# A change to a kernel

A Trainium2 kernel in raw Bass. Each change is traced through the code before it is run; then its result is given, and at the end why.

## The inputs

From the reference program:

~~~python
D_MODEL = 1024
BATCH = 1
SEQ = 256
DEPTH = 2
N_MIXERS = 2
N_MLA_LAYERS = (DEPTH + 1) // 2
N_DIFF_LAYERS = DEPTH // 2
MLA_NOPE = 128
MLA_ROPE = 64
MLA_V = 128
MLA_HEADS = D_MODEL // MLA_V
MLA_Q_LORA = 384
MLA_KV_LORA = 256
MLA_ROPE_THETA = 10000.0
DIFF_HEAD_DIM = 64
DIFF_HEADS = D_MODEL // (2 * DIFF_HEAD_DIM)
DIFF_ROT_DIM = DIFF_HEAD_DIM // 4
ROPE_THETA = 500000.0
D_FF = 4 * D_MODEL
Q_BLOCK = 128
DEEPNORM_ALPHA = (2 * DEPTH) ** 0.25
DEEPNORM_BETA = (8 * DEPTH) ** -0.25
LN_EPS = 1e-5
RMS_EPS = 1e-6
N_MEM = 256
D_MIX = D_MODEL
XA_HEADS = 4
XA_HEAD_DIM = D_MODEL // 16
D_XA = XA_HEADS * XA_HEAD_DIM
D_TOK = D_MIX - D_XA
CONV_WIDTH = 3
ML_HEADS = 4
ML_HEAD_DIM = D_TOK // ML_HEADS
ML_CHUNK = 64
QK_CONV_WIDTH = 4
D_FF_2 = 256 * int(math.ceil(8 * D_MODEL / 3 / 256))
DEEPNORM_ALPHA_2 = (2.0 * DEPTH) ** 0.25
DEEPNORM_BETA_2 = (8.0 * DEPTH) ** -0.25
N_CONV_LAYERS = (DEPTH + 1) // 2
N_MLSTM_LAYERS = DEPTH // 2
D_IN_CONV = 3 * D_TOK + D_XA
def setup_inputs(seed=0):
    out = dict(first_inputs(seed))
    for name, value in second_inputs(seed + 1).items():
        if name != "x":
            out[name + "_2"] = value
    return out
def setup_inputs(seed=0):
    import zlib
    import numpy as np
    out = dict(_drawn_inputs(seed))
    spreads = {}
    factors = {'mla_q_norm': 8.0,
     'mla_kv_norm': 8.0,
     'diff_lambda_q1': 2.986,
     'diff_lambda_q2': 8.0,
     'diff_subln': 8.0,
     'head_norm_g_2': 8.0}
    for name, (base, spread) in spreads.items():
        noise = np.random.default_rng([zlib.crc32(name.encode()), seed]).standard_normal(out[name].shape)
        drawn = base * np.exp(spread * noise) if base else spread * noise
        out[name] = __import__('jax').numpy.asarray(drawn.astype(out[name].dtype))
    for name, factor in factors.items():
        out[name] = (out[name] * factor).astype(out[name].dtype)
    return out
~~~

## The kernel

This version passes the check below. Parts that the changes do not touch are left out, as marked.

~~~python
import math
from contextlib import ExitStack
import numpy as np
import concourse.bass as bass
from concourse import mybir
F32 = mybir.dt.float32
F32R = mybir.dt.float32r
I32 = mybir.dt.int32
ALU = mybir.AluOpType
ACT = mybir.ActivationFunctionType
AX = mybir.AxisListType
P = 128
SLOTS = 6
RING = 4
# ... lines 15 to 22 left out
        self.index, self.src, self.dims = index, src, dims
        self.slot, self.use = index % SLOTS, index // SLOTS + 1
# ... lines 25 to 27 left out
def build(nc, a, out):
    S, D = a["x"].shape[1:]
    TT = S // P
    KC = D // P
# ... lines 32 to 35 left out
    KVL = a["mla_kv_norm"].shape[1]
    ROPE = a["mla_w_dkv"].shape[2] - KVL
# ... lines 38 to 51 left out
    N_LN = 10
# ... lines 53 to 56 left out
    with ctx:
        def sb(name, shape, dt=F32):
            return ctx.enter_context(nc.sbuf_tensor(name, shape, dt))
        def sem(name):
            return ctx.enter_context(nc.semaphore(name))
# ... lines 62 to 66 left out
        xt2 = sb("xt2", [P, 2, KC, S], F32R)
# ... lines 68 to 70 left out
        xthi, xtlo = xt2[:, 0], xt2[:, 1]
# ... lines 72 to 93 left out
        ps = ctx.enter_context(nc.psum_tensor("ps", [P, 8, 512], F32))
        class Arena:
            def __init__(self, base=0):
                self.at = base
            def take(self, *shape):
# ... lines 99 to 105 left out
                return v.rearrange(f"p ({' '.join(names)}) -> p {' '.join(names)}",
                                   **{n_: s_ for n_, s_ in zip(names[1:], shape[1:])})
        def layer_norm_params(n):
            if n < 4:
                kind = ("mix", "ffn")[n % 2]
                return [a[f"ln_{kind}_{w}"][n // 2] for w in "gb"]
            return [a[f"ln_{w}_2"][(n - 4) // 3, (n - 4) % 3] for w in "gb"]
        rows = []
        rows.append(("q_norm", a["mla_q_norm"][0].rearrange("(c p) -> c p", p=P)))
        rows.append(("kv_norm", a["mla_kv_norm"][0].rearrange("(c p) -> c p", p=P)))
        rows.append(("subln", a["diff_subln"]))
        rows.append(("conv_w", a["conv_w_2"][0].rearrange("w (c p) -> (w c) p", p=P)))
        rows.append(("qk_conv_w", a["qk_conv_w_2"][0].rearrange("w (c p) -> (w c) p", p=P)))
        COL, row_dmas, at = {}, [], 0
        for name, src in rows:
            COL[name] = at
            n, done = src.shape[0], 0
            while done < n:
                k = min(n - done, P - at % P)
                row_dmas.append((at // P, at % P, src[done:done + k], k))
# ... lines 126 to 135 left out
        def units(srcs):
            got = []
            for src, dims in srcs:
                u = Unit(len(order), src, dims)
                filled[u.slot] += 16 * u.dmas
                u.loaded = filled[u.slot]
                order.append(u)
                got.append(u)
# ... lines 144 to 150 left out
        TAIL = 3
        class FFN:
            def __init__(self, k, up, gate, down):
                self.k, self.gated = k, gate is not None
                self.steps = up.shape[1] // (2 * P)
                cols = {"U": up, "G": gate}
                lag = 1 if self.gated else RING - 1
                self.seq = []
                for s in range(self.steps):
                    self.seq += [("G", s), ("U", s)] if self.gated else [("U", s)]
                    if lag <= s < self.steps - TAIL + lag:
                        self.seq.append(("D", s - lag))
                self.seq += [("D", s) for s in range(self.steps - TAIL, self.steps)]
                assert len(self.seq) == len(set(self.seq)) == self.steps * (3 if self.gated else 2)
                got = units([by_rows(down, D, 2)[s] if kind == "D" else
                             by_cols(cols[kind], [2 * P * s])[0] for kind, s in self.seq])
                self.unit = dict(zip(self.seq, got))
                self.head = got[:2]
                self.tail = got[-TAIL:]
# ... lines 170 to 179 left out
        def ffn(up, gate, down):
            ffns.append(FFN(len(ffns), up, gate, down))
        ffn(a["ffn_w_up"][0], None, a["ffn_w_down"][0])
        qkv = a["diff_w_qkv"][0].rearrange("(c p) n -> p c n", p=P)
        diff_u = units([(qkv[:, c:c + 2, g * D:(g + 1) * D], (2, D))
                        for g in range(2) for c in range(0, KC, 2)]
# ... lines 186 to 202 left out
        ml_u = units([([(0, DTOK, wmv[:, c:c + 2, 2 * DTOK:3 * DTOK]),
                        (DTOK, DTOK + 2 * MH, wmv[:, c:c + 2, 4 * DTOK:4 * DTOK + 2 * MH])],
                       (2, DTOK + 2 * MH)) for c in range(0, KC, 2)]
                     + by_cols(wm, [4 * DTOK + 2 * MH], DXA)
                     + by_cols(wm, [2 * P * (i + k * TC // 2) for i in range(TC // 2) for k in range(2)])
                     + [(wmv[:, c:c + 2, 3 * DTOK:4 * DTOK], (2, DTOK)) for c in range(0, KC, 2)]
# ... lines 209 to 213 left out
        w_done = [sem(f"w_done{s}") for s in range(SLOTS)]
# ... lines 215 to 219 left out
        def load(sp, u):
            if u.use > 1:
                sp.wait_ge(w_done[u.slot], u.use - 1)
            if type(u.src) is list:
                for lo, hi, src in u.src:
                    sp.dma_start(slot_view(raw, u)[:, :, lo:hi], src).then_inc(w_loaded[u.slot], 16)
            elif u.dmas == 1:
                sp.dma_start(slot_view(raw, u), u.src).then_inc(w_loaded[u.slot], 16)
            else:
                for c in range(u.dmas):
                    sp.dma_start(slot_view(raw, u)[:, c], u.src[:, c]).then_inc(w_loaded[u.slot], 16)
        def split_hi(act, u):
            act.wait_ge(w_loaded[u.slot], u.loaded)
            nc.scalar.activation(whi[:, u.slot, 0:u.size], raw[:, u.slot, 0:u.size],
                                 ACT.Copy).then_inc(w_hi[u.slot], 1)
# ... lines 235 to 239 left out
        def split_half(dve, u, k):
            dve.wait_ge(w_hi[u.slot], u.use)
            half = slice(k * u.size // 2, (k + 1) * u.size // 2)
# ... lines 243 to 245 left out
        def wait_split(pe, u):
            pe.wait_ge(w_lo[u.slot], 2 * u.use)
        def wait_done(eng, u):
            eng.wait_ge(w_done[u.slot], u.use)
        class Splitter:
            def __init__(self, eng, split):
                self.eng, self.split, self.n = eng, split, 0
            def to(self, i):
                while self.n <= min(i, len(order) - 1):
                    self.split(self.eng, order[self.n])
                    self.n += 1
            def after(self, u, ahead=AHEAD):
                self.to(u.index + ahead)
            def half(self, u, k):
                assert self.n == u.index
# ... lines 261 to 271 left out
        par_t = sem("par_t")
        par_c = sem("par_c")
        rope_ang = sem("rope_ang")
        rope_sin = sem("rope_sin")
        acc_bank = sem("acc_bank")
        ln_x = sem("ln_x")
        ln_t = sem("ln_t")
        x_hi = sem("x_hi")
        x_lo = sem("x_lo")
# ... lines 281 to 286 stand in the diff
        f_lo = sem("f_lo")
        out_done = sem("out_done")
        block = ctx.enter_context(nc.Block())
        class Chain:
            def __init__(self, eng, s):
                self.eng, self.s, self.n = eng, s, 0
            def __call__(self, ins):
                self.n += 1
                ins.then_inc(self.s, 1)
# ... lines 296 to 299 left out
        def rsqrt(link, y, v, k):
            t = nt[:, 0, 0:k]
            link(nc.vector.tensor_scalar(y.bitcast(I32), v.bitcast(I32), -0.5, RSQRT_SEED,
                                         ALU.mult, ALU.add))
            for _ in range(3):
# ... lines 305 to 307 left out
                link(nc.vector.scalar_tensor_tensor(out=y, in0=t, scalar=1.5, in1=y,
                                                    op0=ALU.add, op1=ALU.mult))
        def product(out_, w, xs, first, last):
            (wh, wlow), (xh, xl) = w, xs
            m = None
            for n, (p, q) in enumerate(((wh, xh), (wh, xl), (wlow, xh))):
                m = nc.tensor.matmul(out_, p, q, start=first and n == 0, stop=last and n == 2,
                                     skip_group_check=True)
            return m
        def w_parts(u, *ix):
            return tuple(slot_view(t, u)[(slice(None), *ix)] for t in (whi, wlo))
        def t_parts(pair, c, lo=0, n=S):
            return tuple(t[:, c, lo:lo + n] for t in pair)
        xt, yt = (xthi, xtlo), (ythi, ytlo)
        def columns_product(pe, u, c0, outs, act_pair=xt, width=P, off=0, kc=KC):
            for j, o in enumerate(outs):
                for c in range(kc):
# ... lines 325 to 330 stand in the diff
                            first and (c, k) == chunks[0], last and (c, k) == chunks[-1])
            return m
        def acc_piece(u, t, n, pair, chunk0, first, last):
            return rows_product(u, ps[:, 2 * t + n, :], t, [(chunk0 + c, c) for c in range(2)],
                                n * 512, n * 512 + 512, first, last, pair)
        def T(o, i, n=P):
            return nc.tensor.transpose(o, i, ident[0:i.shape[0], 0:i.shape[0]])
        def tchunk(c, lo=0, n=S):
            return ps[:, 4 + c // 2, (c % 2) * S + lo:(c % 2) * S + lo + n]
        def pair(t, b):
            return t[:, 2 * b:2 * b + 2, :].rearrange("p a b -> p (a b)")
        HC = KC // 2
# ... lines 343 to 350 left out
        def ln_turn(pe, n, t, h):
            if n >= 0:
                pe.wait_ge(ln_x, 4 * n + 2 * t + h + 1)
            for c in range(HC):
                k = h * HC + c
                m = T(ps[:, turn_bank(n, t, h), c * P:(c + 1) * P], x[:, t, k * P:(k + 1) * P])
            m.then_inc(ln_t, 1)
        def ln_high(act, n, t, h):
            act.wait_ge(ln_t, turned(n, t, h))
            nc.scalar.activation(half_x(xthi, t, h), turn_view(n, t, h), ACT.Copy).then_inc(x_hi, 1)
        def ln_low(dve, n, t, h):
            dve.wait_ge(x_hi, turned(n, t, h))
            nc.vector.tensor_tensor(half_x(xtlo, t, h), turn_view(n, t, h),
                                    half_x(xthi, t, h).bitcast(F32), ALU.subtract).then_inc(x_lo, 1)
        def wait_x(pe, n, t, h):
            pe.wait_ge(x_lo, turned(n, t, h))
        def ln_residual(dve, link, n, t, j, last_unit):
# ... lines 368 to 371 left out
            half = slice(j * 512, j * 512 + 512)
            link(nc.vector.scalar_tensor_tensor(
                out=res[:, t, half], in0=x[:, t, half], scalar=ALPHA,
                in1=ps[:, 2 * t + j, :], op0=ALU.mult, op1=ALU.add))
            link.mark(nc.vector.bn_stats(stats[:, 2 * t + j, :], res[:, t, half]))
        def ln_normal(dve, link, n, t):
# ... lines 378 to 383 left out
            link.mark(nc.vector.tensor_scalar(w, mv[:, t, 1:2], LN_EPS, -0.5, ALU.add, ALU.mult))
            dve.wait_ge(link.s, link.n - 1)
            link(nc.vector.tensor_scalar(y.bitcast(I32), v.bitcast(I32), -0.5, RSQRT_SEED,
                                         ALU.mult, ALU.add))
            for _ in range(3):
                link(nc.vector.scalar_tensor_tensor(out=k, in0=y, scalar=w, in1=y, op0=ALU.mult,
                                                    op1=ALU.mult))
                link(nc.vector.scalar_tensor_tensor(out=y, in0=k, scalar=1.5, in1=y,
                                                    op0=ALU.add, op1=ALU.mult))
            if t == 0:
                dve.wait_ge(gb_loaded, 32 * (n + 1))
            for h in range(2):
                half = slice(h * 512, h * 512 + 512)
                link(nc.vector.scalar_tensor_tensor(
                    out=res[:, t, half], in0=res[:, t, half], scalar=mv[:, t, 0:1],
                    in1=gb[:, 0, half], op0=ALU.subtract, op1=ALU.mult))
                nc.vector.scalar_tensor_tensor(
                    out=x[:, t, half], in0=res[:, t, half], scalar=y, in1=gb[:, 1, half],
                    op0=ALU.mult, op1=ALU.add).then_inc(ln_x, 1)
        def ln_gpsimd(pool, n):
            pool.wait_ge(ln_x, 4 * (n + 1))
            load_gb(pool, n + 1)
        def load_gb(pool, n):
# ... lines 407 to 431 stand in the diff
            ln_residual(dve, link, n, 0, 0, last_unit)
            ln_residual(dve, link, n, 0, 1, last_unit)
            ln_normal(dve, link, n, 0)
            ln_residual(dve, link, n, 1, 0, last_unit)
            if n < N_LN - 1:
                ln_low(dve, n, 0, 0)
                ln_low(dve, n, 0, 1)
            ln_residual(dve, link, n, 1, 1, last_unit)
            ln_normal(dve, link, n, 1)
            if n < N_LN - 1:
                ln_low(dve, n, 1, 0)
                ln_low(dve, n, 1, 1)
        def tail_scalar(act, n, split, upto):
            split.to(upto)
            for t in range(TT if n < N_LN - 1 else 0):
# ... lines 447 to 449 left out
        def head_tensor(pe, n, head, banks, between):
            k = HEAD_OF[n]
            every = [(c, c) for c in range(KC)]
            for t in range(TT):
                wait_x(pe, n, t, 0)
                for i, u in enumerate(head):
# ... lines 456 to 461 left out
                    elif t == 0:
                        rows_product(u, o, t, every[:6], 0, S, True, False)
                        ln_turn(pe, n, 1, 0)
# ... lines 465 to 467 left out
                    if t == 1:
                        m.then_inc(w_done[u.slot], 1)
                if t == 0:
                    m.then_inc(hd_made, 1)
                    ln_turn(pe, n, 1, 1)
# ... lines 473 to 479 left out
            m.then_inc(hd_turned, 1)
        def head_scalar(act, n, head, split):
            k = HEAD_OF[n]
            for t in range(TT):
                if t == 0:
                    act.wait_ge(hd_made, k + 1)
                else:
                    wait_done(act, head[1])
# ... lines 488 to 494 stand in the diff
            HEAD_OF[n_] = len(HEAD_OF)
        FFN_LN = (0, 2, 3, 5, 6, 8)
        def h_part(s, part):
# ... lines 498 to 522 stand in the diff
            for kind, s in body[1:]:
                if kind != "D":
                    up(kind, s)
                    continue
                u = f.unit[kind, s]
                wait_split(pe, u)
# ... lines 529 to 553 stand in the diff
                nc.scalar.activation(h_part(s, 0), f_view(1), ACT.Copy).then_inc(f_hi, 1)
                split.to(min(f.unit["U", s].index + 4, f.tail[0].index + 4))
# ... lines 556 to 581 stand in the diff
                self.name, self.heads, self.maps, self.causal, self.scale = \
                    name, heads, maps, causal, scale
                self.banks = banks or ((0, maps), (4, 5), (6, 7))
                self.depth = [len(b) for b in self.banks]
                self.width = 3 * P if causal else 4 * P
                self.rows = ((0, P), (P, 3 * P)) if causal else ((0, 2 * P), (2 * P, 4 * P))
                self.blocks = [(0, 0, 0), (1, 1, P), (1, 0, 2 * P)] if causal else \
                    [(0, 0, 0), (0, 1, P), (1, 0, 2 * P), (1, 1, 3 * P)]
                self.place = {(0, 0): 0, (1, 0): P, (1, 1): 2 * P} if causal else \
# ... lines 591 to 599 left out
                self.summed = sem(f"{name}_summed")
            def bank(self, kind, h):
                return self.banks[kind][h % self.depth[kind]]
            def s_bank(self, h, m):
                return ps[:, self.bank(0, h) + m, 0:self.width]
            def t_bank(self, h):
                return self.bank(1, h)
            def o_bank(self, h):
                return ps[:, self.bank(2, h), :]
# ... lines 609 to 613 left out
            def tensor_step(self, pe, i, score, result, read, count0=0):
# ... lines 615 to 620 left out
                if 0 <= h < self.heads:
# ... lines 622 to 624 left out
                    for q, k, c in self.blocks:
                        to = self.place[q, k]
                        last = T(ps[:, self.t_bank(h), to:to + P], self.p[:, h % 2, 0, c:c + P])
                    last.then_inc(self.turned, 1)
                h = i - 3
                if 0 <= h < self.heads:
# ... lines 631 to 633 left out
                    result(h, self.pt[:, h % 2, :], self.o_bank(h)).then_inc(self.summed, 1)
# ... lines 635 to 639 left out
            def vector_step(self, dve, link, i, normalise, read=None):
                if i < self.heads:
                    dve.wait_ge(self.scored, i + 1)
                    maps = ps[:, self.bank(0, i):self.bank(0, i) + self.maps, :]
                    if self.causal:
                        d = maps[:, :, 0:2 * P].rearrange("p m (a b) -> p m a b", b=P)
                        tri = masks[:, 0:1, :].rearrange("p (m a) b -> p m a b", m=1)
                        link(nc.vector.tensor_tensor(
                            d, d, tri.broadcast_to([P, self.maps, 2, P]), ALU.add))
                    top = self.m_at(i)[:, 0:2 * self.maps].rearrange("p (m t) -> p m t", t=2)
                    for t, (lo, hi) in enumerate(self.rows):
# ... lines 651 to 669 left out
            def scalar_step(self, act, i, read):
                if i < self.heads:
# ... lines 672 to 674 left out
                    for m in range(self.maps):
                        for t, (lo, hi) in enumerate(self.rows):
# ... lines 677 to 681 left out
                if 0 <= h < self.heads:
                    act.wait_ge(self.turned, h + 1)
                    if h >= 2:
                        act.wait_ge(self.summed, h - 1)
                    nc.scalar.activation(self.pt[:, h % 2, :], ps[:, self.t_bank(h), 0:self.width],
                                         ACT.Copy).then_inc(self.copied, 1)
                h = i - 3
                if 0 <= h < self.heads:
                    act.wait_ge(self.summed, h + 1)
                    read(h, self.o_bank(h))
        def scale_rows(link, h, p, r, rows_, done):
            for t, (lo, hi) in enumerate(rows_):
# ... lines 694 to 725 left out
        def mla_tensor(pe):
# ... lines 727 to 734 left out
            for group, bank0 in ((dq, 0), (dkv, 2)):
                for j, u in enumerate(group):
                    wait_split(pe, u)
                    for t in range(TT):
                        for c in range(4):
                            if c == 0 and bank0 == 0:
                                wait_x(pe, -1, t, j)
                            m = product(ps[:, bank0 + t, 0:u.dims[1]],
                                        t_parts(xt, 4 * j + c, t * P, P), w_parts(u, c),
                                        4 * j + c == 0, 4 * j + c == KC - 1)
                    m.then_inc(w_done[u.slot], 1)
# ... lines 746 to 752 left out
            for t in range(TT):
                for c in range(QC):
                    m = product(ps[:, t, :], t_parts(xt, c, t * P, P),
                                tuple(w.rearrange("p a b -> p (a b)") for w in w_parts(qp, c)),
                                c == 0, c == QC - 1)
            m.then_inc(w_done[qp.slot], 1)
            pe.wait_ge(par_c, 2)
            turn_latents(range(QC, LC), TT)
            for u, bank in ((qn0, 2), (qn1, 4)):
                wait_split(pe, u)
                for h in range(4):
                    for c in range(QC):
                        m = product(ps[:, bank + h // 2, (h % 2) * S:(h % 2) * S + S],
                                    w_parts(u, c, h), t_parts(xt, c), c == 0, c == QC - 1)
                m.then_inc(w_done[u.slot], 1)
# ... lines 768 to 770 left out
            for h in range(H1):
                if h == 4:
                    pe.wait_ge(m_copied, 2)
                bank = (6 if h < 4 else 2) + (h % 4) // 2
# ... lines 775 to 777 left out
            m.then_inc(w_done[kn.slot], 1)
            def values(t, n):
# ... lines 780 to 784 left out
                if (t, n) == (1, 1):
                    m.then_inc(w_done[v.slot], 1)
# ... lines 787 to 800 left out
            def score(h, banks):
                bank, = banks
# ... lines 803 to 811 left out
            def result(h, pt, o_):
# ... lines 813 to 815 left out
                nc.tensor.matmul(o_[:, 0:S], mla_v[:, 0, vs], pt[:, 0:S], start=True, stop=False,
                                 skip_group_check=True)
                return nc.tensor.matmul(o_[:, P:S], mla_v[:, 1, vs], pt[:, 2 * P:3 * P],
                                        start=False, stop=True, skip_group_check=True)
            def ready(k):
                pe.wait_ge(m_ylo, 2 * k + 2)
# ... lines 822 to 833 left out
        def y_hi(act, signal, c, src):
            nc.scalar.activation(ythi[:, c, :], src, ACT.Copy).then_inc(signal, 1)
# ... lines 836 to 839 left out
        def mla_scalar(act, link, split):
            dq, dkv, (qp, qn0, qn1, kn, v), o = mla_u[0:2], mla_u[2:4], mla_u[4:9], mla_u[9:]
            def latent_highs(chunks):
                for i in chunks:
                    act.wait_ge(m_turned, (1, 1, 2, 3, 3, 4)[i])
                    if i == LC - 1:
                        nc.scalar.activation(mla_kp, latent_bank(i), ACT.Copy).then_inc(m_hi, 1)
# ... lines 847 to 876 left out
            for j in range(2):
                for k in range(2):
                    r = slice(ROPE * k, ROPE * k + ROPE)
                    nc.scalar.activation(
                        mla_qp.rearrange("p (i k) s -> p i k s", k=2)[r, 2 * j:2 * j + 2, k, :],
                        ps[r, 6 + j, :].rearrange("p (i s) -> p i s", s=S),
                        ACT.Copy, scale=mla_att.scale).then_inc(m_copied, 1)
# ... lines 884 to 898 left out
        def mla_vector(dve, link, split):
# ... lines 900 to 922 left out
            for t in range(TT):
                link.mark(nc.vector.tensor_scalar(latent[:, t, QL:QL + KVL], ps[:, 2 + t, 0:KVL],
                                                  rs[:, 2 + t:3 + t], None, ALU.mult))
                src = ps[:, 2 + t, KVL:KVL + ROPE].rearrange("p (a b) -> p a b", a=1)
# ... lines 927 to 935 left out
            for t in range(TT):
                src = ps[:, t, :].rearrange("p (h e) -> p h e", e=ROPE)
# ... lines 938 to 970 left out
        def mem_scalar_t(act, b):
            act.wait_ge(mem_t, b + 1)
            nc.scalar.activation(pair(ythi, b), ps[:, 4 + b, :], ACT.Copy).then_inc(mem_hi, 1)
# ... lines 974 to 977 left out
        def mem_tensor(pe, i, j):
# ... lines 979 to 986 left out
            if j == 1:
                m.then_inc(w_done[u.slot], 1)
        def mem_scalar(act, i):
            wait_done(act, mem_u[i])
            nc.scalar.activation(kvm[:, i // 2, i % 2, :], ps[:, i % 2, :], ACT.Copy).then_inc(mem_c, 1)
# ... lines 992 to 1016 left out
        def diff_tensor(pe):
# ... lines 1018 to 1022 left out
            for t in range(TT):
                wait_x(pe, 1, t, 0)
                for j in range(2):
# ... lines 1026 to 1030 left out
                    if t == 1:
                        m.then_inc(w_done[q[j].slot], 1)
# ... lines 1033 to 1036 left out
            for j in range(2, 4):
# ... lines 1038 to 1042 left out
                m.then_inc(w_done[q[j].slot], 1)
# ... lines 1044 to 1046 left out
            def project_all(group, bank0, before_last):
                for j, u in enumerate(group):
# ... lines 1049 to 1054 left out
                    m.then_inc(w_done[u.slot], 1)
# ... lines 1056 to 1064 left out
            def values(g, t):
# ... lines 1066 to 1074 left out
                if t == 1:
                    m.then_inc(w_done[u.slot], 1)
# ... lines 1077 to 1088 left out
            def score(h, banks):
                if h < 2:
                    pe.wait_ge(d_tc, 6 + 2 * h)
                for q_, k_, lo in ((0, 0, 0), (1, 1, P), (1, 0, 2 * P)):
                    for m_, bank in enumerate(banks):
                        r = slice(DH * m_, DH * m_ + DH)
                        m = nc.tensor.matmul(bank[:, lo:lo + P], d_q[r, h, q_ * P:q_ * P + P],
                                             d_k[r, h, k_ * P:k_ * P + P], start=True, stop=True,
                                             skip_group_check=True)
                return m
            def result(h, pt, o_):
                pe.wait_ge(d_vc, h // 2 + 1)
                vs = slice(h * P, (h + 1) * P)
                nc.tensor.matmul(o_[:, 0:P], pt[:, 0:P], d_v[:, 0, vs], start=True, stop=True,
                                 skip_group_check=True)
# ... lines 1104 to 1124 left out
            def ready(k):
                pe.wait_ge(d_ylo, k + 1)
                if k == 0:
                    pe.wait_ge(mem_c, 3)
                if k == 3:
                    pe.wait_ge(mem_c, 4)
            tail_tensor(pe, 2, o, ready, lambda k: (xt, 2 * k), True)
        def diff_scalar(act, link, split):
# ... lines 1133 to 1140 left out
            for n, group in enumerate((q, k)):
# ... lines 1142 to 1149 left out
                for t in range(TT):
                    nc.scalar.activation(
                        d_toks[n][:, t, :], ps[:, 4 * n + 2 * t:4 * n + 2 * t + 2, :].rearrange(
                            "p a b -> p (a b)"), ACT.Copy).then_inc(d_copied, 1)
                split.after(group[-1], 4 + 2 * n)
            def value_copy(g):
                wait_done(act, v[g])
                nc.scalar.activation(
                    d_v[:, :, g * S:(g + 1) * S],
                    ps[:, g % 2, :].rearrange("p (t e) -> p t e", e=S), ACT.Copy).then_inc(d_vc, 1)
# ... lines 1160 to 1163 left out
            def read(h, o_):
# ... lines 1165 to 1170 left out
                nc.scalar.activation(
                    d_o[:, :, h * P:(h + 1) * P], o_[:, 0:2 * P].rearrange("p (t e) -> p t e", e=P),
                    ACT.Copy).then_inc(d_oc, 1)
# ... lines 1174 to 1192 left out
        def diff_vector(dve, link, split):
            q, k, v, o = (diff_u[4 * g:4 * g + 4] for g in range(4))
            for n, group in enumerate((q, k)):
# ... lines 1196 to 1201 left out
                for t in range(TT):
                    dve.wait_ge(d_copied, TT * n + t + 1)
                    tok = d_toks[n][:, t, :].rearrange("p (h e) -> p h e", e=DH)[:, :, 0:ROT]
                    src = d_src[:, t]
# ... lines 1206 to 1246 left out
        def cross(name, layer, xq, mem, ylo, count0, banks=None):
# ... lines 1248 to 1253 left out
            def score(h, banks):
                bank, = banks
                for t in range(TT):
                    m = nc.tensor.matmul(bank[:, t * S:(t + 1) * S],
                                         xq[rows_of(h), h // 2, t * P:(t + 1) * P],
                                         keys[rows_of(h), h // 2, :], start=True, stop=True,
                                         skip_group_check=True)
                return m
            def result(h, pt, o_):
                for t in range(TT):
                    m = nc.tensor.matmul(o_[rows_of(h), 0:S], vals[:, t, h * XD:(h + 1) * XD],
                                         pt[:, t * S:(t + 1) * S], start=t == 0, stop=t == TT - 1,
                                         skip_group_check=True)
                return m
            def read_hi(h, o_):
                nc.scalar.activation(ythi[rows_of(h), TC + h // 2, :], o_[rows_of(h), 0:S],
                                     ACT.Copy).then_inc(yhi, 1)
# ... lines 1271 to 1306 left out
        def conv_tensor(pe):
            o = conv_u[3 * TRI + 1:]
            def features(i, g):
# ... lines 1310 to 1313 left out
                columns_product(pe, u, 0, [ps[:, c_bank(g), j * S:(j + 1) * S] for j in range(2)]) \
                    .then_inc(w_done[u.slot], 1)
# ... lines 1316 to 1323 left out
            def ready(k):
                if k == 2:
                    pe.wait_ge(c_xlo, XH)
                else:
                    pe.wait_ge(c_ylo, (2, 4, 0, 6)[k])
            tail_tensor(pe, 5, o, ready, lambda k: (yt, 2 * C_WO[k]), True)
        def conv_scalar(act, link, split):
            def high(i):
                act.wait_ge(c_tok, i + 1)
                for j in range(2):
                    nc.scalar.activation(ythi[:, 2 * i + j, :], c_y[:, i % 2, j, :],
                                         ACT.Copy).then_inc(c_yhi, 1)
            def gate(i):
# ... lines 1337 to 1340 left out
                nc.scalar.activation(c_c[:, i % 2].rearrange("p a b -> p (a b)"),
                                     ps[:, c_bank(0), :], ACT.Copy).then_inc(c_copied, 1)
# ... lines 1343 to 1476 left out
        def ml_tensor(pe):
# ... lines 1478 to 1483 left out
            def qk_unit(j, halves=(0, 1)):
# ... lines 1485 to 1493 left out
                if 1 in halves:
                    m.then_inc(w_done[u.slot], 1)
# ... lines 1496 to 1509 left out
            def maxima(h):
# ... lines 1511 to 1514 left out
                nc.tensor.matmul(mask_bank(h), sel[:, h, :], rowt[:, 3, :], start=True,
                                 stop=True, skip_group_check=True).then_inc(L["l_mb"], 1)
            def score(h):
# ... lines 1518 to 1522 left out
                pieces = head_rows(h)
# ... lines 1524 to 1529 left out
            def numerator(h):
# ... lines 1531 to 1540 left out
                nc.tensor.matmul(b[:, 0:n1], sc[:, 0:P], l_v[:, 0, h, :], start=True, stop=True,
                                 skip_group_check=True)
                nc.tensor.matmul(b[:, n1:2 * n1], sc[:, P:S], l_v[:, 0, h, :], start=True,
                                 stop=False, skip_group_check=True)
                nc.tensor.matmul(b[:, n1:2 * n1], sc[:, S:3 * P], l_v[:, 1, h, :], start=False,
                                 stop=True, skip_group_check=True).then_inc(L["l_num"], 1)
            for t in range(TT):
                wait_x(pe, 7, t, 0)
                for j in range(2):
                    wait_split(pe, VG[j])
                    m = token_pieces(VG[j], j, t)
                    if t == 1:
                        m.then_inc(w_done[VG[j].slot], 1)
# ... lines 1554 to 1556 left out
            for j in range(2, 4):
# ... lines 1558 to 1561 left out
                m.then_inc(w_done[VG[j].slot], 1)
            wait_split(pe, XQ)
            columns_product(pe, XQ, 0, [ps[:, qk_bank(1), n * S:(n + 1) * S] for n in range(2)]) \
                .then_inc(w_done[XQ.slot], 1)
# ... lines 1566 to 1592 left out
            for j, u in enumerate(OU):
# ... lines 1594 to 1604 left out
                m.then_inc(w_done[u.slot], 1)
# ... lines 1606 to 1611 left out
            for t in range(TT):
# ... lines 1613 to 1615 left out
                if t == 1:
                    m.then_inc(w_done[WO[0].slot], 1)
# ... lines 1618 to 1621 left out
            tail_tensor(pe, 8, WO[1:], lambda k: pe.wait_ge(L["l_ylo"], 1), lambda k: (yt, 2 * k), False,
                        lambda: pe.wait_ge(L["l_ylo"], TT))
        def ml_scalar(act, link, split):
# ... lines 1625 to 1648 left out
            for t in range(TT):
                nc.scalar.activation(
                    l_v[:, t, :, 0:MD],
                    ps[:, 2 * t:2 * t + 2, :].rearrange("p a b -> p (a b)")[:, 0:DTOK].rearrange(
                        "p (h e) -> p h e", e=MD), ACT.Copy).then_inc(L["l_vc"], 1)
# ... lines 1654 to 1713 left out
        def ml_vector(dve, link, split):
# ... lines 1715 to 1729 left out
            def gate(j):
# ... lines 1731 to 1734 left out
                nc.vector.scalar_tensor_tensor(out=q, in0=q, scalar=1.0,
                                               in1=l_s[:, j % 2].rearrange("p a b -> p (a b)"),
                                               op0=ALU.add, op1=ALU.mult).then_inc(L["l_qkd"], 1)
            def masked(h):
# ... lines 1739 to 1743 left out
                nc.vector.tensor_tensor(w_[:, S:3 * P], mask_bank(h)[:, P:S], mtril[:, 0:P],
                                        ALU.add).then_inc(L["l_ed"], 1)
# ... lines 1746 to 1795 left out
            a_, b_, m_ = rowt[:, 0, :], rowt[:, 1, :], rowt[:, 3, :]
            link(nc.vector.tensor_tensor_scan(rowt[:, 2, :], ones[0:MH, :], b_, 0.0,
                                              op0=ALU.mult, op1=ALU.add))
            nc.vector.tensor_tensor(a_, a_, rowt[:, 2, :], ALU.subtract).then_inc(L["l_row"], 1)
# ... lines 1800 to 1803 left out
            nc.vector.tensor_tensor(rowt[:, 2, :], rowt[:, 2, :], m_, ALU.add).then_inc(L["l_row"], 1)
# ... lines 1805 to 1912 left out
        def start_loads(sp):
            for k, r, src, n in row_dmas:
                sp.dma_start(par_rows[r:r + n, k, :], src).then_inc(row_loaded, 16)
# ... lines 1916 to 1949 left out
        def start_vector(dve, link, split):
# ... lines 1951 to 1958 left out
            nc.vector.tensor_reduce(out=lam_e[:, :], in_=lam_t[:, :, :], axis=AX.X,
                                    op=ALU.add).then_inc(lam_s, 1)
# ... lines 1961 to 2009 left out
        def _(sp):
# ... lines 2011 to 2015 left out
            for t in range(TT):
                for h in range(2):
                    sp.wait_ge(ln_x, 4 * (N_LN - 1) + 2 * t + h + 1)
# ... lines 2019 to 2022 left out
        def _(pool):
            start_gpsimd(pool)
            pool.wait_ge(m_ylo, KC)
# ... lines 2026 to 2073 left out
def kernel(**inputs):
# ... lines 2075 to 2079 left out
    for name in INPUTS:
        v = np.ascontiguousarray(inputs[name])
        arrays[f"in_{name}"] = v
        aps[name] = nc.dram_tensor(f"in_{name}", v.shape, mybir.dt.from_np(v.dtype),
                                   kind="ExternalInput").ap()
# ... lines 2085 to 2088 left out
~~~

## The check

Each version is built for the chip and then run in the instruction-level simulator with its race detector on. The run must end, and the outputs must be finite and agree with the reference within bounds. A version can fail by a data race, a semaphore race, a deadlock, NaN or inf, wrong values, a read of memory that it has not written, or a refusal by the build. The simulator fills memory that was never written with NaN and refuses most reads of bytes that still belong to an earlier tile.

## Change 1, to the kernel above

~~~diff
--- before.py
+++ after.py
@@ -281,6 +281,8 @@
         hd_copied = sem("hd_copied")
         hd_turned = sem("hd_turned")
         hd_made = sem("hd_made")
+        f_part = sem("f_part")
+        f_sum = sem("f_sum")
         f_act = sem("f_act")
         f_h = sem("f_h")
         f_hi = sem("f_hi")
@@ -325,6 +327,18 @@
                     m = product(o, w_parts(u, c, slice(off + j * width, off + (j + 1) * width)),
                                 t_parts(act_pair, c0 + c), c == 0, c == kc - 1)
             return m
+        def columns_both(u, bank):
+            for j in range(2):
+                o = ps[:, bank + j, :]
+                for c in range(KC):
+                    wh, wlow = w_parts(u, c, slice(j * P, (j + 1) * P))
+                    nc.tensor.matmul(o.rearrange("p (a n) -> p a n", a=2), wh, xt2[:, :, c, :],
+                                     start=c == 0, stop=False, skip_group_check=True)
+                    m = nc.tensor.matmul(o[:, S:2 * S], wlow, xthi[:, c, :], start=False,
+                                         stop=c == KC - 1, skip_group_check=True)
+            return m
+        def both_halves(bank, k):
+            return ps[:, bank:bank + 2, k * S:(k + 1) * S]
         def rows_product(u, o, t, chunks, lo, hi, first, last, act_pair=xt):
             for c, k in chunks:
                 m = product(o, t_parts(act_pair, c, t * P, P), w_parts(u, k, slice(lo, hi)),
@@ -407,25 +421,30 @@
             for k, src in enumerate(layer_norm_params(n)):
                 pool.dma_start(gb[:, k, :], src.rearrange("(a n) -> a n", a=1).broadcast_to([P, D])) \
                     .then_inc(gb_loaded, 16)
-        def tail_tensor(pe, n, tail, ready, src, opens, second=None, early=0):
+        def tail_tensor(pe, n, tail, ready, src, opens, second=None, early=0, late=False):
+            end = len(tail) - 1
             for t in range(TT):
                 if t == 1 and second:
                     second()
-                for j in range(2):
-                    for k, u in enumerate(tail):
-                        if t + j == 0 and k < early:
-                            continue
-                        if t + j == 0:
-                            wait_split(pe, u)
-                            ready(k)
-                        if t + j == 2 and k == len(tail) - 1 and n < N_LN - 1:
-                            ln_turn(pe, n, 0, 0)
-                            ln_turn(pe, n, 0, 1)
-                        tiles, chunk0 = src(k)
-                        m = acc_piece(u, t, j, tiles, chunk0, opens and k == 0, k == len(tail) - 1)
-                        if t + j == 2:
-                            m.then_inc(w_done[u.slot], 1)
-                    if t + j < 2:
+                pieces = [(j, k) for j in range(2) for k in range(end + 1)]
+                if late and t == 0:
+                    pieces.remove((0, end))
+                    pieces.insert(2 * end - 1, (0, end))
+                for j, k in pieces:
+                    u = tail[k]
+                    if t + j == 0 and k < early:
+                        continue
+                    if t + j == 0:
+                        wait_split(pe, u)
+                        ready(k)
+                    if t + j == 2 and k == end and n < N_LN - 1:
+                        ln_turn(pe, n, 0, 0)
+                        ln_turn(pe, n, 0, 1)
+                    tiles, chunk0 = src(k)
+                    m = acc_piece(u, t, j, tiles, chunk0, opens and k == 0, k == end)
+                    if t + j == 2:
+                        m.then_inc(w_done[u.slot], 1)
+                    elif k == end:
                         m.then_inc(acc_bank, 1)
         def tail_vector(dve, link, n, split, last_unit, upto):
             split.to(upto)
@@ -488,7 +507,7 @@
                 if k:
                     act.wait_ge(hd_turned, k)
                 nc.scalar.activation(ht[:, t, :], ps[:, 2 * t, :], ACT.Copy).then_inc(hd_copied, 1)
-                split.to(head[1].index + 1 + t)
+                split.to(head[1].index + (1 if t == 0 else 3))
         def wait_head(eng, n):
             eng.wait_ge(hd_turned, HEAD_OF[n] + 1)
         for n_ in (0, 2, 3, 4, 5, 6, 8):
@@ -498,25 +517,32 @@
             return yt2[:, part, 2 * (s % RING):2 * (s % RING) + 2, :].rearrange("p a b -> p (a b)")
         def f_view(k):
             return arena[:, k * 2 * S:(k + 1) * 2 * S]
+        def f_half(k):
+            return f_view(int(k)).rearrange("p (a n) -> p a n", a=2)
         def f_bank(f, kind, s):
-            if f.gated:
-                return 4 + 2 * (s % 2) + (kind == "U")
-            return 4 + s % 4
-        ffn_base, n_ = [], 0
+            if (kind, s) in f.seq[:2]:
+                return 1 + 2 * f.seq.index((kind, s))
+            return 4 + 2 * (kind == "U" if f.gated else s % 2)
+        ffn_base, sum_base, act_base, n_, m_, a_ = [], [], [], 0, 0, 0
         for f in ffns:
             ffn_base.append(n_)
+            sum_base.append(m_)
+            act_base.append(a_)
+            a_ += f.steps if f.gated else 2
             n_ += f.steps
+            m_ += 2 * (f.steps - 1) if f.gated else f.steps - 2
+        def summed(f, kind, s):
+            return sum_base[f.k] + (2 * s - (kind == "G") if f.gated else s - 1)
         def ffn_tensor(pe, f):
             base, n = ffn_base[f.k], FFN_LN[f.k]
             def up(kind, s):
                 u = f.unit[kind, s]
                 wait_split(pe, u)
                 if f.gated and s >= 2:
-                    pe.wait_ge(f_act if kind == "G" else f_h, base + s - 1)
+                    pe.wait_ge(f_sum, summed(f, kind, s - 1))
                 if not f.gated and s >= 4:
-                    pe.wait_ge(f_h, base + s - 3)
-                columns_product(pe, u, 0, [ps[:, f_bank(f, kind, s), j * S:(j + 1) * S]
-                                           for j in range(2)]).then_inc(w_done[u.slot], 1)
+                    pe.wait_ge(f_sum, summed(f, kind, s - 2))
+                columns_both(u, f_bank(f, kind, s)).then_inc(w_done[u.slot], 1)
             body = f.seq[2:len(f.seq) - TAIL]
             heads = [f_bank(f, *key) for key in f.seq[:2]]
             head_tensor(pe, n, f.head, heads, lambda: up(*body[0]))
@@ -529,25 +555,36 @@
                 pe.wait_ge(f_lo, base + s + 1)
                 for t in range(TT):
                     for j in range(2):
+                        if s == 0 and t + j == 2:
+                            pe.wait_ge(f_h, base + (1 if f.gated else 2))
                         m = acc_piece(u, t, j, yt, 2 * (s % RING), s == 0, False)
                 m.then_inc(w_done[u.slot], 1)
             s0 = f.steps - TAIL
             tail_tensor(pe, n + 1, f.tail, lambda k: pe.wait_ge(f_lo, base + s0 + k + 1),
-                        lambda k: (yt, 2 * ((s0 + k) % RING)), False)
+                        lambda k: (yt, 2 * ((s0 + k) % RING)), False, late=True)
         def ffn_scalar(act, f, split):
             base, n = ffn_base[f.k], FFN_LN[f.k]
+            def part(kind, s):
+                wait_done(act, f.unit[kind, s])
+                nc.scalar.activation(f_half(kind == "U" and f.gated), both_halves(
+                    f_bank(f, kind, s), 1), ACT.Copy).then_inc(f_part, 1)
             head_scalar(act, n, f.head, split)
             for s in range(f.steps):
                 kind = "G" if f.gated else "U"
+                if base + s > 0:
+                    act.wait_ge(f_h, base + s)
                 if f.unit[kind, s] in f.head:
                     wait_head(act, n)
+                    nc.scalar.activation(f_view(0), ps[:, f_bank(f, kind, s), :],
+                                         ACT.Silu if f.gated else ACT.Relu).then_inc(f_act, 1)
                 else:
-                    wait_done(act, f.unit[kind, s])
-                if base + s > 0:
-                    act.wait_ge(f_h, base + s)
-                nc.scalar.activation(f_view(0), ps[:, f_bank(f, kind, s), :],
-                                     ACT.Silu if f.gated else ACT.Relu).then_inc(f_act, 1)
+                    part(kind, s)
+                    if f.gated:
+                        act.wait_ge(f_sum, summed(f, "G", s))
+                        nc.scalar.activation(f_view(0), f_view(2), ACT.Silu).then_inc(f_act, 1)
                 split.to(f.unit["U", s].index + (TAIL if f.gated and s == f.steps - 1 else 2))
+                if f.gated and f.unit["U", s] not in f.head:
+                    part("U", s)
                 act.wait_ge(f_h, base + s + 1)
                 if s >= RING:
                     wait_done(act, f.unit["D", s - RING])
@@ -556,26 +593,40 @@
             tail_scalar(act, n + 1, split, f.tail[0].index + 4)
         def ffn_vector(dve, link, f, split):
             base, n = ffn_base[f.k], FFN_LN[f.k]
-            split.to(f.head[1].index + 2)
+            def add(kind, s):
+                dve.wait_ge(f_part, summed(f, kind, s))
+                nc.vector.tensor_tensor(f_half(2 + (kind == "U" and f.gated)),
+                                        f_half(kind == "U" and f.gated),
+                                        both_halves(f_bank(f, kind, s), 0),
+                                        ALU.add).then_inc(f_sum, 1)
+                dve.wait_ge(f_sum, summed(f, kind, s))
+            split.to(f.head[1].index + 3)
             for s in range(f.steps):
-                dve.wait_ge(f_act, base + s + 1)
-                if f.gated:
-                    if f.unit["U", s] in f.head:
-                        wait_head(dve, n)
-                    else:
-                        wait_done(dve, f.unit["U", s])
                 if base + s > 0:
                     dve.wait_ge(f_lo, base + s)
-                nc.vector.scalar_tensor_tensor(out=f_view(1), in0=f_view(0),
-                                               scalar=0.5 if f.gated else 1.0,
-                                               in1=ps[:, f_bank(f, "U", s), :],
-                                               op0=ALU.mult, op1=ALU.mult).then_inc(f_h, 1)
+                head = f.unit["U", s] in f.head
+                if f.gated and not head:
+                    add("G", s)
+                    split.to(f.unit["U", s].index + (TAIL if s == f.steps - 1 else 2))
+                if not head:
+                    add("U", s)
+                if f.gated or head:
+                    dve.wait_ge(f_act, act_base[f.k] + s + 1)
+                    if f.gated and head:
+                        wait_head(dve, n)
+                    nc.vector.scalar_tensor_tensor(
+                        out=f_view(1), in0=f_view(0), scalar=0.5 if f.gated else 1.0,
+                        in1=ps[:, f_bank(f, "U", s), :] if head else f_view(3),
+                        op0=ALU.mult, op1=ALU.mult).then_inc(f_h, 1)
+                else:
+                    nc.vector.scalar_tensor_tensor(
+                        out=f_view(1), in0=f_view(2), scalar=0.0, in1=f_view(2), op0=ALU.max,
+                        op1=ALU.mult).then_inc(f_h, 1)
                 split.to(f.unit["U", s].index + 2)
                 dve.wait_ge(f_hi, base + s + 1)
                 nc.vector.tensor_tensor(h_part(s, 1), f_view(1), h_part(s, 0).bitcast(F32),
                                         ALU.subtract).then_inc(f_lo, 1)
-                split.to(min(f.unit["U", s].index + (2 + TAIL if f.gated and s == f.steps - 2 else 4),
-                             f.tail[0].index + 3))
+                split.to(min(f.unit["U", s].index + 4, f.tail[0].index + 3))
             tail_vector(dve, link, n + 1, split, f.tail[-1], f.tail[0].index + 4)
         class Attention:
             def __init__(self, name, heads, maps, causal, scale, mem, banks=None):
~~~

### Trace

1. The hunks in order.
 - Semaphores `f_part` and `f_sum` are added.
 - `columns_both` and `both_halves` are added. A unit now fills two PSUM banks, `bank` and `bank + 1`; each holds a 256-column half 0 and half 1.
 - `tail_tensor` gets `late` and a flattened `pieces` list.
 - `head_scalar` splits to `head[1].index + 3` after t=1.
 - `f_half`, a new `f_bank`, `sum_base`, `act_base` and `summed` are added. FFN heads move to banks 1 and 3; other units use 4,5 or 6,7.
 - `ffn_tensor` waits on `f_sum`, and D0 waits on `f_h`.
 - `ffn_scalar` gains `part`. `ffn_vector` gains `add`, which writes `f_view(2)` and `f_view(3)`.

2. Arithmetic of `columns_both`. For each j and c, `wh` times `xt2[:, :, c, :]` (shape [128,2,256], 512 columns) writes hi products to columns 0:256 and lo products to 256:512. Then `wlow` times `xthi` adds into `o[:, S:2 * S]`. Half 0 plus half 1 is the old three-product sum. The 512 fp32 outputs fill exactly one bank, the limit that the Trainium skill's PSUM page gives. Does `start` clear another open group? Per that page the clear covers one bank, and each `o` owns its bank. The c=0 start also covers all 512 columns before the first `wlow` add. Half 0 never gets `stop`; the page says `last_mm` has no observable effect, and the call passes `skip_group_check=True`. Legal.

3. `tail_tensor` with `late`, end=2, t=0. The list without (0,2) is (0,0),(0,1),(1,0),(1,1),(1,2); inserting at 3 gives (0,0),(0,1),(1,0),(0,2),(1,1),(1,2). Could a unit be used before its wait? Units 0, 1 and 2 first appear with j=0, where `wait_split` and `ready` run. `acc_bank` rises at (0,2), then (1,2), then at the end of t=1,j=0: three increments in bank order 0,1,2, as before. `w_done` still comes with t+j=2. Vector reading bank 0 meets PE only in banks 1 to 3. The order holds.

4. Head banks 1 and 3 against the accumulators. D0 visits (0,0) bank 0, (0,1) bank 1, (1,0) bank 2, (1,1) bank 3. Is bank 1 still being read? D0 first waits `f_lo, base + 1`, which follows `f_h` base+1, and that follows the Scalar and Vector reads of step 0: bank 1 in both kinds, bank 3 too when gated. In the ungated FFN bank 3 holds U1, read in step 1; only (1,1) has t+j == 2, and there `pe.wait_ge(f_h, base + 2)` stands. That is the right piece.
 Are banks 1 and 3 free for the head transposes? `wait_x(pe, n, 1, 0)` before the t=1 products implies `ln_x` for t=1, after `ln_residual` read banks 2 and 3. The transpose lines themselves are left out, but the products of t=1 precede them in PE's order.

5. Counters. Gated: `summed` for s=1 is base+1 (G), base+2 (U); s=10 ends at base+20, equal to `2 * (f.steps - 1)` with 11 steps. Ungated: s=2 gives 1, s=15 gives 14 = steps-2. Scalar issues `part` in G,U order, as Vector issues `add`, so `f_part` uses the same numbers. `f_act` rises per gated step, and twice in an ungated FFN; `a_` adds exactly that, and only head steps wait for it ungated. Each semaphore has one incrementing engine.

6. PSUM reuse. Gated G2 in banks 4,5 waits for the sum of G1; that `add` itself waited for `f_part`, so both readers are finished. Ungated U4 (banks 4,5) waits for the sum of U2, value 1. Do Scalar and Vector read one bank together? `part` reads half 1, and `add` reads half 0 only after `f_part`. `part("U")` in 6,7 may overlap `add("G")` in 4,5: different banks. `add` has one PSUM and one SBUF tensor input, as the PSUM page allows for VectorE.

7. SBUF views, gated s=1.
 - `part("G")` overwrites view 0. STT of s=0 read it; Scalar waited `f_h, base + 1`.
 - `add("G")` reads 0, writes 2. Silu waits `f_sum`, reads 2, writes 0.
 - `part("U")` overwrites view 1, which the subtract of s=0 read. Is that ordered? Vector waits `f_lo, base + 1` before `add("G")`, and Scalar already waited for that add's `f_sum`. Yes.
 - `add("U")` reads 1, writes 3, and Vector waits for its own `f_sum` before STT overwrites 1 and reads 3. That closes the same-engine read-after-write.
 - At s=2 `add("G")` rewrites view 2: Silu of s=1 finished before the `f_act` that Vector awaited.
 Ungated: view 0 is rewritten after `f_h`, whose STT followed the add; view 2 is rewritten after `f_lo`. STT computes max(x,0)·x, equal to the former relu(x)·x.

8. Deadlock through the six slots: splitting unit i needs unit i-6 done.
 - Heads: splitting to position 4 needs position -2, a unit of the finished previous sublayer. Vector's initial split to 4 needs Scalar's, which comes after `wait_done(head[1])`; units 0 and 1 were split in the tail before.
 - Gated positions: U_s=3s, D_{s-1}=3s+1 up to s=8; G9=26, U9=27, G10=28, U10=29, tail 30..32. At s=2 Scalar splits to 8 (needs G1 done), then 10 (needs D0, earlier in PE order than G2). End of s covers 3s+4, enough for the next G, U and D. At s=9 the middle covers 29; the end covers 31, needing 25 (D7). At s=10 the middle goes to 32 and the end to 33, needing 26 and 27, already finished.
 - Vector splits after `add("G")` to U+2; Scalar reaches the same number after Silu, which needs only that add. It does not wait for `part("U")` first.
 - Ungated: U_s=2s-3 from s=3. s=5 at 7 splits to 9 and 11, needing 3 and 5. Last, s=15 at 27 splits to 31, needing 25. No cycle.
 - The ungated `f_h` base+2 wait inside D0 needs step 1, fed by the head alone.

9. `f_view(2)` and `f_view(3)` enlarge the FFN use of `arena` from 1024 to 2048 fp32 columns. Could something else live there meanwhile? The arena size and the `Arena(base)` users are left out, and so are the Pool loads after `pool.wait_ge(m_ylo, KC)`. The printed lines neither show nor exclude a prefetch into that range. The sublayers' own tensors are finished before the LN that feeds each FFN.

10. Turn banks are left out, but up-units start only after all of x is split, so both readers of every turned bank are finished. In the tail, `ln_turn` follows the last `f_lo`, after every read of banks 4..7.

11. Forecast: no printed line fails. The riskiest new access is `part("U")` writing view 1, closed by `act.wait_ge(f_sum, summed(f, "G", s))` behind Vector's `f_lo` wait. The remaining doubt is the unseen tenancy of arena columns 1024 to 2047, which would appear as a data race. A pass is expected.

Verdict before the run: it passes the check (chance of passing: 80 in 100).

### Result

The version passed the check. It also gave the right result on a Trainium2 chip.

## Why change 1 passed

A near version deadlocked:

~~~text
DeadlockException: Deadlock detected!
simulate(): machine quiescent with 8 timeline(s) still parked — deadlock:
  Core 0: ACT waits for DVE, DVE waits for ACT.
  Core 0: ACT is stuck at I-1566 (Activation, kernel.py:584): f_sum (Sem147) is 46 and must be >= 47. DVE I-3737 (TensorTensor, kernel.py:598) would add 1, but comes 3 instructions after I-3733, where DVE is stuck; 61 more instructions would add to it.
  Core 0: DVE is stuck at I-3733 (EventSemaphore, just before kernel.py:237): w_hi3 (Sem109) is 21 and must be >= 22. ACT I-1568 (Activation, kernel.py:233) would add 1, but comes 1 instruction after I-1566, where ACT is stuck; 22 more instructions would add to it.
[cut]
~~~

From that version to this one:

~~~diff
--- before.py
+++ after.py
@@ -608,5 +608,5 @@
                 if f.gated and not head:
                     add("G", s)
-                    split.to(f.unit["U", s].index + 2)
+                    split.to(f.unit["U", s].index + (TAIL if s == f.steps - 1 else 2))
                 if not head:
                     add("U", s)
@@ -627,6 +627,5 @@
                 nc.vector.tensor_tensor(h_part(s, 1), f_view(1), h_part(s, 0).bitcast(F32),
                                         ALU.subtract).then_inc(f_lo, 1)
-                split.to(min(f.unit["U", s].index + (2 + TAIL if f.gated and s == f.steps - 2 else 4),
-                             f.tail[0].index + 3))
+                split.to(min(f.unit["U", s].index + 4, f.tail[0].index + 3))
             tail_vector(dve, link, n + 1, split, f.tail[-1], f.tail[0].index + 4)
         class Attention:
~~~

The place most easily broken is the split order between Scalar and Vector near the end of a gated FFN. `split_lo` waits on `w_hi`, which Scalar raises, while Scalar's Silu waits on `f_sum`, which Vector's `add("G", s)` raises. So Vector must not, before `add("G", 10)`, ask for a unit that Scalar splits only after Silu 10.

With 11 steps U9 is position 27, U10 is 29 and the tail is 30 to 32. Scalar ends step 9 at 27 + 4 = 31 and reaches 29 + `TAIL` = 32 only after Silu 10. The version now ends Vector's step 9 at `split.to(min(f.unit["U", s].index + 4, f.tail[0].index + 3))`, also 31, and takes 32 after `add("G", 10)`.

The near version used `2 + TAIL` at `s == f.steps - 2`: 27 + 5 = 32. Vector then waited for a split that Scalar had queued behind Silu 10. The message shows this: ACT needs `f_sum` 47, and DVE needs `w_hi3` 22, which ACT would raise just after its stuck Activation. With two ungated FFNs first (inferred), 47 = 28 + 19, the sum of G10 in the third. That the awaited unit is position 32 is likely; the message does not name it.

The rule comes from the code and the message: each engine's queue runs in order.

The trace in hindsight. Step 8 decided it, with step 5's counts. It saw that Scalar reaches Vector's mid-step target after Silu and needs only that add, but for the end of step 9 it checked slot reuse (31 needs 25) and did not compare the two engines there.

Step 6 is false in "may overlap `add("G")` in 4,5": `part("U", s)` follows `act.wait_ge(f_sum, summed(f, "G", s))`, and the next G add awaits a later `f_part`, so they never overlap.

Step 8 is false in "Vector splits after `add("G")` to U+2" for s=10: it is U+3, 29 + 3 = 32.

Steps 4, 9 and 10 rested partly on left-out lines. The passing run settles step 9's arena doubt for this build.

To carry over. When a change makes two in-order engines wait on each other inside a step, compare, before each wait, how far each has advanced any shared prefetch, especially in the last two trips where the look-ahead constant changes.
